# A change to a kernel

A Trainium2 kernel in Tile. Each change is traced through the code before it is run; then its result is given, and at the end why.

## The inputs

From the reference program:

~~~python
D_MODEL = 2048
BATCH = 1
SEQ = 512
DEPTH = 2
N_MIXERS = 2
N_ATTN_LAYERS = (DEPTH + 1) // 2
N_RWKV_LAYERS = DEPTH // 2
N_VRES_LAYERS = max(N_RWKV_LAYERS - 1, 0)
DA_HEAD_DIM = 128
DA_VALUE_DIM = 2 * DA_HEAD_DIM
DA_HEADS = D_MODEL // DA_VALUE_DIM
DA_WIDTH = DA_HEADS * DA_VALUE_DIM
DA_IN_COLS = 4 * DA_WIDTH
ROPE_THETA = 10000.0
Q_BLOCK = 128
RW_HEAD_DIM = 64
RW_HEADS = D_MODEL // RW_HEAD_DIM
RW_WIDTH = RW_HEADS * RW_HEAD_DIM
DECAY_RANK = max(32, int(round(1.8 * D_MODEL ** 0.5 / 32)) * 32)
ICLR_RANK = max(32, int(round(1.8 * D_MODEL ** 0.5 / 32)) * 32)
VRES_RANK = max(32, int(round(1.3 * D_MODEL ** 0.5 / 32)) * 32)
RW_IN_COLS = 4 * RW_WIDTH + DECAY_RANK + ICLR_RANK
RW_SPLITS = [RW_WIDTH, 2 * RW_WIDTH, 3 * RW_WIDTH, 4 * RW_WIDTH, 4 * RW_WIDTH + DECAY_RANK]
GN_EPS = 64e-5
NORM_EPS = 1e-6
kernel_name = "hybrid_diffattn_rwkv7_interleaved"
F32 = jnp.float32
~~~

The reference program's inputs, by name, type and shape:

~~~text
x: float32 [1, 512, 2048]
positions: int32 [1, 512]
norm_w: float32 [2, 2048]
da_w_in: float32 [1, 2048, 8192]
da_q_gain: float32 [1, 128]
da_k_gain: float32 [1, 128]
da_lam_q1: float32 [1, 128]
da_lam_k1: float32 [1, 128]
da_lam_q2: float32 [1, 128]
da_lam_k2: float32 [1, 128]
da_subln_w: float32 [1, 256]
da_w_out: float32 [1, 2048, 2048]
rw_w_in: float32 [1, 2048, 8384]
rw_mu: float32 [1, 8384]
rw_w0: float32 [1, 2048]
rw_decay_up: float32 [1, 96, 2048]
rw_a0: float32 [1, 2048]
rw_iclr_up: float32 [1, 96, 2048]
rw_k_k: float32 [1, 2048]
rw_k_a: float32 [1, 2048]
rw_r_k: float32 [1, 32, 64]
rw_gn_w: float32 [1, 2048]
rw_gn_b: float32 [1, 2048]
rw_w_out: float32 [1, 2048, 2048]
rw_vres_down: float32 [0, 2048, 64]
rw_vres_mu: float32 [0, 64]
rw_v0: float32 [0, 2048]
rw_vres_up: float32 [0, 64, 2048]
~~~

## The kernel

This version passes the check below. Parts that the changes do not touch are left out, as marked.

~~~python
import math
from contextlib import ExitStack
import numpy as np
import concourse.bacc as _bacc
import concourse.bass as bass
import concourse.tile as tile
from concourse import mybir
from concourse._compat import with_exitstack
from concourse.bass_utils import run_bass_kernel_spmd
from concourse.masks import make_identity
F32 = mybir.dt.float32
F32R = mybir.dt.float32r
# ... lines 13 to 19 left out
P = 128
D = 2048
T = 512
KT = D // P
# ... lines 24 to 30 left out
AHEAD, SCAN, SOLVE = 2000, 3000, 4000
def ahead(offset):
    def deco(f):
        def g_(g, *a, **k):
            with g.tc.high_priority(offset=offset):
# ... lines 36 to 52 left out
def load_w(g, raw, part, k0, ks, queue=None):
    w, c = part
    with g.tc.issue_after(g.last) if g.last and not queue else ExitStack():
        ld = (queue or g.nc.sync).dma_start(out=raw[:, ks.start : ks.stop], in_=w[c][:, k0 + ks.start : k0 + ks.stop])
    g.last = ld.ins if g.last and not queue else g.last
    return ld.ins
def add_w(g, raw, part, k0):
    w, c = part
    return g.nc.gpsimd.dma_start(out=raw[:], in_=w[c][:, k0 : k0 + KG], accum_op=ALU.add).ins
@urgent
def split_w(g, parts, kg, cols, k0, raw=None, fine=False, turn=None):
# ... lines 64 to 71 left out
    for ks in [slice(k, k + 1) for k in range(kg)] if fine else [slice(0, kg)]:
        k = k0 + ks.start
        with ExitStack() as after:
            for ins in g.made[-1] if turn and g.made else ():
                after.enter_context(g.tc.issue_after(ins))
            a = nc.scalar.copy(hi[:, ks], raw[:, ks])
            d = nc.vector.tensor_sub(lo[:, ks], raw[:, ks], hi[:, ks].bitcast(F32))
        if turn:
            turn(ks.stop - ks.start, a.ins, d.ins)
# ... lines 81 to 91 left out
class Chain:
# ... lines 93 to 95 left out
    def step(self, g):
        with g.tc.high_priority(offset=SCAN):
            self.wait = next(self.steps, None)
        for on, done in enumerate((g.state, g.copied)):
            if done and g.later and g.later[0][0] == on:
                with g.tc.issue_after(done.ins):
                    g.later.pop(0)[1]()
        g.state = g.copied = None
        if self.wait is None:
            g.chains.remove(self)
    def finish(self, g):
        while self.wait is not None:
            with g.tc.issue_after(g.m.ins):
                self.step(g)
def tick(g, m):
    g.m = m
    if g.chains:
        c = g.chains[0]
        c.wait -= 1
        if c.wait <= 0:
            with g.tc.issue_after(m.ins):
                c.step(g)
def unit_tok(g, aH, aL, parts, cols, npp=NT, more=None, late=True, turn=None, behind=None):
# ... lines 119 to 123 left out
    for k0 in range(0, KT, KG):
# ... lines 125 to 129 left out
        for i, (k, t) in enumerate(order):
# ... lines 131 to 134 left out
            with g.tc.issue_after(behind) if behind and not m else ExitStack():
# ... lines 136 to 192 left out
def copy_out(g, dst, ps):
    with g.tc.high_priority(offset=AHEAD):
        for d, p in zip(dst, ps):
            m = g.nc.scalar.copy(d, p[:])
    return m.ins
# ... lines 198 to 240 left out
def head_vg(g, h, vg, G):
# ... lines 242 to 252 left out
    g.gated = ta.ins, gd.ins
    return V, VL, G
def attention(g, h, qkT, qkL, sq, V, VL, G, gap, rows=None, keys=()):
# ... lines 256 to 309 left out
    def turn_y(t):
# ... lines 311 to 335 left out
        for c, (hh, hl) in enumerate(last):
            nc.scalar.activation(hh[:, ts], pv[:, c], AF.Copy, scale=g.subw[:, c : c + 1])
            g.rowsplit = nc.vector.scalar_tensor_tensor(hl[:, ts], pv[:, c], g.subw[:, c : c + 1],
                                                        hh[:, ts].bitcast(F32), ALU.mult, ALU.subtract).ins
    for i in range(NT + 3):
# ... lines 341 to 344 left out
        if i < NT + 2:
            yield 12
# ... lines 347 to 354 left out
        if i == 0 and keys:
            yield 7
            turn_qk(*keys[0])
            yield 9
            turn_qk(*keys[1], "pc")
            yield max(gap - 28, 6)
        else:
            yield gap - 12
    if rows is not None:
        rows += last
def split_row(g, yr):
# ... lines 366 to 369 left out
    g.rowsplit = nc.vector.tensor_sub(hl[:], yr, hh[:].bitcast(F32)).ins
    return hh, hl
def split_rows(g, src, tags, bufs, n=KT, late=KT, behind=()):
    out = []
    for k in range(n):
        yr = g.work.tile([P, T], F32, name="yr", tag=tags[k % len(tags)], bufs=bufs)
        g.nc.sync.dma_start(out=yr[:], in_=src[k * P : (k + 1) * P, :])
        with ExitStack() as after:
            for ins in behind if k >= late else ():
                after.enter_context(g.tc.issue_after(ins))
# ... lines 380 to 383 left out
def input_sums(g, pairs, late):
# ... lines 385 to 410 left out
    for k in range(NH4):
        (a, b), (c, d) = [(pairs[k][:, i, 0:256], pairs[k][:, i, 256:512]) for i in range(2)]
        if late:
            with g.tc.high_priority(offset=SCAN if k < 2 else 0):
# ... lines 415 to 428 left out
def take(g, acc, ps, op=ALU.add, of=None):
    with g.tc.high_priority(offset=SCAN):
        for a, p, o in zip(acc, ps, of or acc):
            g.nc.vector.tensor_tensor(out=a, in0=o, in1=p[:], op=op)
def unit_head(g, aps, h, t1s, sq, turned):
# ... lines 434 to 442 left out
    def load(i, k0, parts):
        pool, tag, bufs = (g.work, "Te", 1) if i == N - 1 else (g.wraw, "wraw", 3)
        raw = pool.tile([P, KG, 512], F32, name="wraw", tag=tag, bufs=bufs)
        g.loaded = load_w(g, raw, parts, k0 + i * KG, slice(0, KG))
        return raw
    def split(raw):
# ... lines 449 to 453 left out
    def products(out, lhs, raw, start=False, end=False):
        wt = split(raw)
# ... lines 456 to 464 left out
    def all_groups(out, lhs, raw, start=False, end=False, then=None, also=None):
        added = None
        for i in range(N):
# ... lines 468 to 472 left out
            for x, k0, n in adds:
                with g.tc.issue_after(added) if added else ExitStack():
                    added = add_w(g, x, k0[0], k0[1] + n * KG)
    def s4(out, keep, start=False, end=False):
        def raw(i):
            keep.append(load(i, NH4, c2))
            if last and i == 0:
                g.reloaded = g.loaded
# ... lines 481 to 531 left out
class Rows:
    def __init__(self, pairs, i):
        self.pairs, self.i = pairs, i
    def __getitem__(self, k):
        return self.pairs[k][self.i]
NS = 6
PLACES = {"11": (0, 0), "12": (0, 1), "21": (1, 0), "22": (1, 1)}
def sum_forms(g, src, i, rows, homes):
    nc = g.nc
    for r, k0 in zip(rows, (i * KG, NS + i * KG)):
        if isinstance(src, list):
            for k in range(KG):
                with g.tc.issue_after(g.rowsplit):
                    nc.vector.tensor_add(r[:, k], *(x[:].bitcast(F32) for x in src[k0 + k]))
        else:
            with g.tc.issue_after(g.begun):
# ... lines 548 to 550 left out
    for nm, o, x, y, op in (("S1", d, b, d, ALU.subtract), ("S3", b, a, b, ALU.subtract),
                            ("S2", d, d, a, ALU.subtract), ("S4", c, c, d, ALU.add)):
        with g.tc.issue_after(g.rowsplit):
# ... lines 554 to 569 left out
def seven(g, w, load, rows, sums, c1, c2, acc, Ts, banks, done, begin=None):
# ... lines 571 to 592 left out
    def take(nm, ps, op=ALU.add):
        with g.tc.high_priority(offset=SCAN):
# ... lines 595 to 655 left out
def layer0(g, aps):
    nc, tc = g.nc, g.tc
    lx = ExitStack()
    g.lc = lx.enter_context(tc.tile_pool(name="lc0", bufs=1))
    with ExitStack() as cx:
        g.work = cx.enter_context(tc.tile_pool(name="work", bufs=2))
        t1_tile = lambda: g.work.tile([P, 512], F32, name="t1", tag="t1", bufs=4)
        pairs = [g.work.tile([P, 2, T], F32, name="pair", tag=tag, bufs=1)
                 for tag in ("acc1", "G", "V", "VL", "Ta", "Tb", "Tc", "Td")]
        xT = [p[:, i] for i in range(2) for p in pairs]
        ss = g.const.tile([P, NT], F32, name="ss0")
        def load_x(k, n):
            for k in range(k, k + n):
                with tc.issue_after(g.last) if g.last else ExitStack():
                    g.last = nc.sync.dma_start(out=xT[k], in_=aps["xT"][:, k]).ins
# ... lines 671 to 673 left out
        def warm_up(n, m=None):
            for _ in range(n):
                with tc.issue_after(m) if m else ExitStack():
                    m = nc.tensor.matmul(warm[:, :P], g.ident[:], g.ident[:], start=True, stop=True).ins
            return m
        with tc.high_priority(offset=AHEAD):
            g.first += [(g.wraw.tile([P, 2, 512], F32, name="wraw", tag="wraw"), i == 0) for i in range(3)]
            g.prm_a = g.const.tile([P, 32], F32, name="norms")
            first = nc.scalar.dma_start(out=xT[0], in_=aps["xT"][:, 0]).ins
            with tc.issue_after(first):
                first = nc.scalar.dma_start(out=g.prm_a[:], in_=aps["norm_w"]).ins
# ... lines 685 to 688 left out
            with tc.issue_after(first):
# ... lines 690 to 699 left out
        def turn(n, a, d):
            for k in range(len(g.hH), len(g.hH) + n):
                with tc.high_priority(offset=AHEAD), tc.issue_after(a), tc.issue_after(d):
# ... lines 703 to 708 left out
        for cb, tags in enumerate((("qkL",), ("sA2",), ("sC2",), ("qkL",))):
            n = NT // len(tags)
            xs = []
            for i, tag in enumerate(tags):
                xr = g.work.tile([P, n, 512], F32, name=f"x{cb}", tag=tag, bufs=1)
                with tc.issue_after(g.made[(7, 10, 15, 15)[cb]][0]):
# ... lines 715 to 717 left out
            for t in range(NT):
                junk = g.work.tile([P, 512], F32, name="junkx", tag="al", bufs=1)
                with tc.issue_after(g.made[12 + t][0] if cb == 0 else copied):
                    nc.scalar.activation(junk[:], xs[t], AF.Square, accum_out=sc[:, t, cb : cb + 1])
        nc.vector.reduce_sum(ss[:], sc[:], AX.X)
        nc.vector.tensor_scalar(ss[:], ss[:], 1.0 / D, EPS, ALU.mult, ALU.add)
# ... lines 724 to 729 left out
        masked = nc.gpsimd.affine_select(out=g.mask[:], in_=g.mask[:], compare_op=ALU.is_ge, fill=NEG,
                                base=(NT - 1) * P, pattern=[[-1, T]], channel_multiplier=1).ins
        with tc.issue_after(g.made[9][0]), tc.issue_after(g.made[9][1]):
            with tc.issue_after(masked):
                rope_tables(g, aps)
        with tc.issue_after(copied), tc.issue_after(g.made[-1][1]), tc.issue_after(masked):
# ... lines 736 to 738 left out
        with tc.issue_after(g.made[9][1]):
            nc.vector.tensor_scalar(g.subw[:], g.subw[:], 0.5 * (1.0 - LAMBDA_INIT), None, ALU.mult)
        before = None
        for h in range(NH):
# ... lines 743 to 747 left out
            def keys(n, t1s=t1s, qkT=qkT):
                for t in range(n):
                    turn_qk(g, t1s, *qkT, t)
                    if t < n - 1:
                        yield 20
# ... lines 753 to 755 left out
            else:
# ... lines 757 to 759 left out
                input_sums(g, pairs, False)
# ... lines 761 to 767 left out
                input_sums(g, pairs, True)
# ... lines 769 to 775 left out
        for k in range(KT - 2):
            rows.append([g.hp.tile([P, T], F32R, name=n, tag=n) for n in ("hH", "hL")])
            for x, d in zip(rows[k], g.ys):
                with tc.issue_after(g.reloaded):
                    loaded = nc.sync.dma_start(out=x[:].bitcast(F32), in_=d[k * P : (k + 1) * P, :]).ins
# ... lines 781 to 787 left out
        def new_x(cb):
            xq = g.work.tile([P, NT, 512], F32, name="xq", tag=("sA", "sB", "qkL", "qkT")[cb], bufs=1)
            with tc.issue_after(loaded):
# ... lines 791 to 794 left out
        def store_x(cb, t):
            xr = xs[cb][:, t, :]
            junk = g.work.tile([P, 512], F32, name="junkx", tag="a", bufs=1)
            with tc.high_priority(offset=SCAN if cb > 1 else 0):
# ... lines 799 to 836 left out
        def normalise(half):
            with tc.high_priority(offset=SOLVE if half.start else 0):
                nc.vector.reduce_sum(ss[:, half], g.ssx[:, half], AX.X)
                nc.vector.tensor_scalar(ss[:, half], ss[:, half], 1.0 / D, EPS, ALU.mult, ALU.add)
# ... lines 841 to 844 left out
        def more_h(n, m):
            for k in range(len(g.hH), min(n, KT)):
                xq, c0 = xs[k // 4], k % 4 * P
                ps = g.ps.tile([P, 512], F32, name="xT", tag="pa", bufs=2)
                for t in range(NT):
                    if c0 == 0 and t >= 2:
                        scale(k // 4, t)
                    with tc.issue_after(m.ins) if m else ExitStack():
                        nc.tensor.transpose(ps[:, t * P : (t + 1) * P], xq[:, t, c0 : c0 + P], g.ident[:])
                with tc.high_priority(offset=AHEAD):
                    make_h(g, ps[:], KT + k)
        def half_h(k, half, m, bank=(g.ps, "pa", 2)):
            ps = bank[0].tile([P, 512], F32, name="xT", tag=bank[1], bufs=bank[2])
            for i in range(2):
                xq, c0 = xs[(k + i) // 4], (k + i) % 4 * P
                for t in range(2):
# ... lines 861 to 863 left out
                    with tc.issue_after(m.ins) if m else ExitStack():
                        nc.tensor.transpose(ps[:, at : at + P], xq[:, tt, c0 : c0 + P], g.ident[:])
            for i in range(2):
                with tc.high_priority(offset=AHEAD if half else SOLVE):
# ... lines 868 to 908 left out
def make_h(g, ps, col, k=None, half=None):
# ... lines 910 to 918 left out
    return m.ins, d.ins
# ... lines 920 to 951 left out
C = 64
NC_ = T // C
HALF = 32
# ... lines 955 to 958 left out
def rwkv_consts(g, aps):
# ... lines 960 to 963 left out
    with g.tc.issue_after(g.made[-1][0]):
        for t, n in ((pb, "rw_cols"), (g.mu, "rw_mu_cols"), (g.mut, "rw_mu_lora")):
            nc.scalar.dma_start(out=t[:], in_=aps[n])
    yield 10
    g.omu = c.tile([P, 64], F32, name="omu")
    g.omut = c.tile([RK, 2], F32, name="omut")
    with g.tc.issue_after(g.gated[1]):
# ... lines 971 to 983 left out
        nc.vector.tensor_copy(o[C:], g.prm[second][C:])
        g.prm[nm] = o
    yield 8
def rwkv_masks(g):
    nc, c = g.nc, g.lc
    g.rmask = c.tile([P, NC_, C], BF16, name="rmask")
    nc.gpsimd.memset(g.rmask[:], 1.0)
    nc.gpsimd.memset(g.rmask[:, :, 0:1], 0.0)
    g.TT = [c.tile([P, NC_, 2, C], F32, name=f"TT{i}") for i in range(2)]
    for TT in g.TT:
        nc.gpsimd.memset(TT[:], 0.0)
    g.hdec = c.tile([P, 1], F32, name="hdec")
    nc.gpsimd.memset(g.hdec[:], -0.5 * DECAY)
    bones = g.work.tile([P, P], F32, name="bones", tag="X", bufs=1)
    nc.gpsimd.memset(bones[:], 0.0)
    nc.gpsimd.memset(bones[0:C, 0:C], 1.0)
    nc.gpsimd.memset(bones[C:P, C:P], 1.0)
    g.ones = c.tile([P, P], F32R, name="ones")
    nc.vector.tensor_copy(g.ones[:], bones[:])
LAG = 2
class Pair:
    pass
def mus(g, i, j):
    n = i * 16 + j
    return g.mu[:, n : n + 1], g.omu[:, n : n + 1]
def sum_channels(g, out, ones, x):
    h, l = x
    g.nc.tensor.matmul(out, ones, h[:], start=True, stop=False)
    g.nc.tensor.matmul(out, ones, l[:], start=False, stop=True)
def stage1(g, j, k, up):
    nc, w = g.nc, g.work
    p = Pair()
    col = lambda n: g.prm[n][:, j : j + 1]
    ch = lambda ap: ap.rearrange("p (c t) -> p c t", c=NC_)
    th = []
    for i, nm in enumerate(("hw0", "ha0")):
        (uH, uL), (xH, xL) = up, g.dwda[i]
        ps = g.ps.tile([P, 512], F32, name="pt", tag="pb", bufs=2)
        mm3(nc, ps[:], uH[:, i, :], uL[:, i, :], xH[:], xL[:], True, True)
        o = w.tile([P, T], F32, name=f"th{i}", tag=f"th{i}", bufs=1)
        nc.scalar.activation(o[:], ps[:], AF.Tanh, bias=col(nm), scale=0.5)
        th.append(o)
    lw, tha = th
    nc.scalar.activation(lw[:], lw[:], AF.Identity, bias=g.hdec[:], scale=-0.5 * DECAY)
    l = w.tile([P, NC_, C], F32, name="l", tag="l", bufs=1)
    m = g.small.tile([P, NC_], F32, name="m", tag="m", bufs=3)
    p.E = w.tile([P, NC_, C + 1], F32, name="E", tag="E", bufs=1)
    p.gam = g.small.tile([P, NC_], F32, name="gam", tag="gam", bufs=3)
    p.AR = w.tile([P, NC_, 2, C], F32, name="AR", tag="AR", bufs=3)
    p.BK = w.tile([P, NC_, 2, C], F32, name="BK", tag="BK", bufs=1)
    p.f = w.tile([P, T], F32, name="f", tag="f", bufs=1)
    def decays():
        nc.vector.tensor_tensor_scan(l[:].rearrange("p c t -> p (c t)"), g.rmask[:].rearrange("p c t -> p (c t)"),
                                     lw[:], 0.0, ALU.mult, ALU.add)
        nc.vector.tensor_scalar(m[:], l[:, :, C - 1], 0.5, None, ALU.mult)
        nc.vector.tensor_sub(l[:], l[:], m[:, :, None].to_broadcast([P, NC_, C]))
    def exponentials():
        nc.scalar.activation(p.E[:, :, 0], m[:], AF.Exp, scale=-1.0)
        nc.scalar.activation(p.E[:, :, 1:], l[:], AF.Exp)
        nc.scalar.activation(l[:], l[:], AF.Exp, scale=-1.0)
        nc.scalar.activation(p.f[:], tha[:], AF.Identity, bias=col("omka"), scale=col("hka"))
    def queries():
        nc.vector.tensor_mul(p.f[:], p.f[:], k[:])
        nc.vector.scalar_tensor_tensor(p.AR[:, :, 0, :], ch(k[:]), col("nkk"), p.E[:, :, 0:C], ALU.mult, ALU.mult)
        nc.vector.tensor_mul(l[:], ch(k[:]), l[:])
    def scales():
        for i in range(2):
            nc.scalar.activation(p.BK[:, :, i, :], ch(tha[:]), AF.Identity, bias=col(f"bk_b{i}"),
                                 scale=col(f"bk_s{i}"))
    def keys():
        nc.vector.tensor_mul(p.BK[:], p.BK[:], l[:, :, None, :].to_broadcast([P, NC_, 2, C]))
        p.k2 = w.tile([P, T], F32, name="k2", tag="k2", bufs=1)
        nc.scalar.activation(p.k2[:], k[:], AF.Square, scale=col("kk"))
        nc.vector.tensor_add(p.gam[:, 0 : NC_ - 1], m[:, 0 : NC_ - 1], m[:, 1:NC_])
        nc.scalar.activation(p.gam[:, 0 : NC_ - 1], p.gam[:, 0 : NC_ - 1], AF.Exp)
    g.later += [(0, decays), (1, exponentials), (0, queries), (1, scales), (1, keys)]
    return p
def stage2(g, j, r, p):
    nc = g.nc
    while g.later:
# ... lines 1064 to 1072 stand in the diff
    for t in range(NT):
        nc.tensor.matmul(ps[t * 32 : t * 32 + 32, :P], g.ones[:, C - 16 : C + 16].bitcast(F32),
                         p.k2[:, t * P : (t + 1) * P], start=True, stop=True, tile_position=(0, t * 32))
    ss = w.tile([P, P], F32, name="ssl", tag="ssl", bufs=1)
    with g.tc.high_priority(offset=SOLVE):
        nc.scalar.copy(ss[:], ps[:, :P])
        for h in range(2):
            nc.sync.dma_start(
                out=g.ltd[j % 2, :, h, :, HALF, :].rearrange("b (q c) t -> q c b t", q=NT),
                in_=ss[16 * h : P : 32, :].rearrange("q (c b t) -> q c b t", c=2, b=2))
    p.G = w.tile([P, NC_, 2, 2, C], F32, name="G1", tag="G1", bufs=2)
    p.BKT = w.tile([P, NC_, P], F32, name="BKT", tag="BKT", bufs=2)
    halves = []
    for c0, tag in ((0, "pb"), (4, "pc")):
        gp = [g.ps.tile([P, 512], F32, name="gp", tag=tag, bufs=2) for _ in range(2)]
        halves.append((c0, gp))
        for i in range(4):
            for h, r_ in ((0, slice(0, C)), (1, slice(C, P))):
                m = nc.tensor.matmul(gp[h][:, i * P : (i + 1) * P], BK[r_, c0 + i, :, :], p.AR[r_, c0 + i, :, :],
                                     start=True, stop=True)
    if before:
        with g.tc.issue_after(m.ins):
            before.step(g)
    for c0, gp in halves:
        for h in range(2):
            nc.scalar.copy(p.G[:, c0 : c0 + 4, :, h, :], gp[h][:].rearrange("p (u x t) -> p u x t", u=4, x=2))
    with g.tc.high_priority(offset=SOLVE if j == D // P - 1 else 0):
        for half in range(2):
            for h in range(2):
                q0 = h * C + half * HALF
                nc.sync.dma_start(
                    out=g.ltd[j % 2, half, h, :, 0:HALF].rearrange("c s t -> s c t"),
                    in_=p.G[q0 : q0 + HALF, :, 0, h, half * HALF : (half + 1) * HALF])
def mask_gram(g, p, h):
    nc = g.nc
    for r_ in [slice(h * C, h * C + C)]:
        nc.gpsimd.affine_select(out=p.G[r_, :, 0, 1 - h, :], in_=p.G[r_, :, 0, 1 - h, :], compare_op=ALU.is_ge,
                                fill=0.0, base=-1, pattern=[[0, NC_], [1, C]], channel_multiplier=-1)
        nc.gpsimd.affine_select(out=p.G[r_, :, 1], in_=p.G[r_, :, 1], compare_op=ALU.is_ge, fill=0.0, base=0,
                                pattern=[[0, NC_], [0, 2], [1, C]], channel_multiplier=-1)
def turn_keys(g, p, c0):
    nc = g.nc
    ps = g.ps.tile([P, 512], F32, name="pt", tag="pb", bufs=2)
    for i in range(4):
        nc.tensor.transpose(ps[:, i * P : (i + 1) * P], p.BK[:, c0 + i].rearrange("p s t -> p (s t)"), g.ident[:])
    nc.scalar.copy(p.BKT[:, c0 : c0 + 4], ps[:].rearrange("p (c k) -> p c k", c=4))
@ahead(SOLVE)
def t_solve(g, j, p, split):
    nc, w = g.nc, g.work
    NQ = HALF // NG
    LT = w.tile([P, HALF + 1, HALF], F32, name="LT", tag="LT", bufs=1)
    Tm = w.tile([P, NQ, HALF], F32, name="Tm", tag="Tm", bufs=1)
    tmp = w.tile([P, NQ * HALF], F32, name="tmpl", tag="tmpl", bufs=1)
    for i in range(NG):
        ld = nc.gpsimd.dma_start(out=LT[i * 32 : i * 32 + 32], in_=g.ltd[j % 2].rearrange("b h c s t -> (b h c) s t"))
    n2 = LT[:, HALF, :]
    nc.vector.tensor_scalar(n2, n2, 1e-24, None, ALU.max)
    nc.vector.reciprocal(n2, n2)
    nc.gpsimd.memset(Tm[:], 0.0)
    tf = Tm[:].rearrange("p q t -> p (q t)")
    for i in range(NG):
        nc.gpsimd.memset(tf[i * 32 : i * 32 + 32, i :: HALF + NG], 1.0)
    def steps(a, b):
        for i in range(a, b):
            n, s = HALF - 1 - i, i // NG + 1
            tt = tmp[:, : n * s].rearrange("p (a b) -> p a b", a=s)
            nc.vector.scalar_tensor_tensor(tt, LT[:, i : i + 1, i + 1 :].to_broadcast([P, s, n]), n2[:, i : i + 1],
# ... lines 1140 to 1153 stand in the diff
GAP_D, GAP_X, GAP_T = 18, 10, 8
PARTS = 0, 21, 29, HALF - 1
def t_combine(g, j, p, lead):
    nc, w, TT = g.nc, g.work, g.TT[j % 2]
    for h in range(2):
        for half in range(2):
            o, l0 = half * HALF, half * 16 + h * NC_
            g.blocks = nc.sync.dma_start(
                out=TT[h * C + o : h * C + o + HALF, :, h, o : o + HALF],
                in_=g.td[j % 2].rearrange("q (g l) t -> (q g) l t", g=NG)[:, l0 : l0 + NC_, :]).ins
    T1 = w.tile([P, NC_, HALF], F32, name="T1", tag="T1", bufs=1)
    X = w.tile([P, NC_, HALF], F32, name="X", tag="X", bufs=1)
    px = g.ps.tile([P, 512], F32, name="px", tag="pd", bufs=1)
    yield lead
    for h in range(2):
        r_ = slice(h * C, h * C + C)
        with g.tc.issue_after(g.centred) if g.centred else ExitStack():
            nc.vector.transpose(T1[r_], TT[r_, :, h, 0:HALF])
    yield GAP_T
    N = NC_ * HALF
    blocks = [(h, h * C, slice(h * C, h * C + HALF), slice(h * C + HALF, h * C + C)) for h in range(2)]
    for c in range(NC_):
        for h, b0, lo, hi in blocks:
            nc.tensor.matmul(px[hi, c * HALF : (c + 1) * HALF], p.G[lo, c, 0, h, HALF:C], T1[lo, c, :],
                             start=True, stop=True, tile_position=(b0, b0 + HALF))
    for _, _, _, hi in blocks:
        g.lower = nc.scalar.copy(X[hi], px[hi, :N].rearrange("p (c s) -> p c s", c=NC_)).ins
    for h, b0, _, _ in blocks:
        r_ = slice(b0, b0 + C)
        copy = nc.gpsimd.tensor_copy if LAG < j < D // P - 1 else nc.scalar.copy
        copy(p.G[r_, :, 0, h, :], p.AR[r_, :, 0, :])
    yield GAP_X
    for c in range(NC_):
        for h, b0, lo, hi in blocks:
            nc.tensor.matmul(px[lo, N + c * HALF : N + (c + 1) * HALF], X[hi, c, :], TT[hi, c, h, HALF:C],
                             start=True, stop=True, tile_position=(b0 + HALF, b0))
    for h, b0, lo, _ in blocks:
        nc.scalar.copy(TT[lo, :, h, HALF:C], px[lo, N:].rearrange("p (c s) -> p c s", c=NC_))
    yield GAP_T
def stage_v(g, j, p, vps):
    nc, w = g.nc, g.work
    col = lambda n: g.prm[n][:, j : j + 1]
    ps = g.ps.tile([P, 512], F32, name="pt", tag="pd", bufs=1)
    sum_channels(g, ps[:], g.ones[:], p.rfs)
    v = shift_mix(g, vps, P, *mus(g, 2, j), "v", 1)
    p.y = w.tile([P, T], F32, name="y", tag="y", bufs=4)
    with g.tc.high_priority(offset=2 * SOLVE if 0 < j <= LAG else 0):
        nc.vector.tensor_mul(p.y[:], ps[:], v[:])
    nc.scalar.activation(p.y[:], p.y[:], AF.Identity, bias=col("hgb"))
    p.v = v
def turn_values(g, p):
    nc, w, v = g.nc, g.work, p.v
    p.VS = w.tile([P, NC_, 2, C], F32, name="VS", tag="VS", bufs=2)
    ps = g.ps.tile([P, 512], F32, name="pt", tag="pd", bufs=1)
    for t in range(NT):
        nc.tensor.transpose(ps[:, t * P : (t + 1) * P], v[:, t * P : (t + 1) * P], g.ident[:])
    pv = ps[:].rearrange("p (t h n) -> p t h n", t=NT, h=2)
    for h in range(2):
        for par in range(2):
            nc.scalar.copy(p.VS[(1 - h) * C : (2 - h) * C, par : NC_ : 2, h, :], pv[par * C : par * C + C, :, h, :])
def gate(g, j, gps, tag="v", later=None):
    nc, w = g.nc, g.work
    gt = shift_mix(g, gps, P, *mus(g, 3, j), tag, 1)
    th = w.tile([P, T], F32, name="thg", tag="thg", bufs=1)
    nc.scalar.activation(th[:], gt[:], AF.Tanh, scale=0.5)
    def weighted():
        with g.tc.issue_after(g.solved) if later else ExitStack():
            nc.vector.scalar_tensor_tensor(gt[:], th[:], 1.0, gt[:], ALU.add, ALU.mult)
        return gt
    return weighted if later else weighted()
def gated(g, j, p, gt, last=False):
    g.nc.vector.tensor_mul(gt[:], gt[:], p.y[:])
    if last:
        return
    g.nc.gpsimd.dma_start(out=g.yd2[j * P : (j + 1) * P, :], in_=gt[:])
HEADS = ((0, slice(0, C)), (1, slice(C, P)))
def chain(g, j, p, delay, gap, gap_s, others=(), lead=GAP_D - GAP_T):
    def steps():
        yield from t_combine(g, j, p, lead)
        yield from scan_pair(g, j, p, gap, gap_s, dict(others))
    p.chain = Chain(g, steps(), delay)
    return p.chain
def scan_pair(g, j, p, gap, gap_s, others):
    nc, w, VS = g.nc, g.work, p.VS
    both = lambda ap: ap.rearrange("p h n -> p (h n)")
    p.SA = w.tile([P, NC_ - 1, C], F32, name="SA", tag="SA", bufs=1)
    for h, r_ in HEADS:
        g.begun = nc.gpsimd.memset(VS[r_, 0, h, :], 0.0).ins
    for c in range(NC_):
# ... lines 1243 to 1250 left out
        if 0 < c < NC_ - 1:
            Sg = w.tile([P, C], F32, name="Sg", tag="Sg", bufs=2)
            nc.gpsimd.tensor_scalar(Sg[:], p.SA[:, c - 1, :], p.gam[:, c : c + 1], None, ALU.mult)
        yield gap
# ... lines 1255 to 1257 left out
        yield gap
        if c == NC_ - 1:
# ... lines 1260 to 1262 left out
        for h, r_ in HEADS:
            s_ = sm[r_, o + h * C : o + h * C + C]
            if c:
                g.state = nc.vector.scalar_tensor_tensor(VS[r_, c + 1, h, :], s_, p.gam[r_, c : c + 1], Sg[r_, :],
                                                         ALU.mult, ALU.add)
            else:
                nc.vector.tensor_scalar(VS[r_, c + 1, h, :], s_, p.gam[r_, c : c + 1], None, ALU.mult)
        if c in others:
            others[c]()
        yield gap_s
    outputs(g, j, p)
    centre(g, p)
def outputs(g, j, p):
    nc = g.nc
    p.Y = [g.ps.tile([P, 512], F32, name="Y", tag="pc", bufs=2) for _ in range(2)]
    place = lambda h, c: p.Y[h][c % 2 * C : c % 2 * C + C, c // 2 * C : c // 2 * C + C]
    for c in range(NC_):
        for h, _ in HEADS:
            nc.tensor.matmul(place(h, c), p.G[:, c, 1, h, :], p.VS[:, c, h, :], start=c < 2, stop=c == 0,
                             skip_group_check=True)
    for c in range(1, NC_):
        for h, r_ in HEADS:
            nc.tensor.matmul(place(h, c), p.AR[r_, c, 1, :], p.SA[r_, c - 1, :], start=False, stop=True,
                             skip_group_check=True)
def centre(g, p):
    nc, w, Y = g.nc, g.work, p.Y
    s1 = g.small.tile([P, NT, 2], F32, name="s1", tag="s1", bufs=3)
    p.yc = w.tile([P, 2 * NT, C], F32, name="yc", tag="yc", bufs=1)
    for h in range(2):
        yg = Y[h][:, : NT * C].rearrange("p (t n) -> p t n", t=NT)
        nc.vector.reduce_sum(s1[:, :, h], yg, AX.X)
        nc.vector.tensor_scalar(s1[:, :, h], s1[:, :, h], 1.0 / C, None, ALU.mult)
        c = nc.vector.tensor_sub(p.yc[:, h::2, :], yg, s1[:, :, h : h + 1].to_broadcast([P, NT, C]))
    g.centred = c.ins
def group_norm(g, j, p):
    p.chain.finish(g)
    nc, w, yc = g.nc, g.work, p.yc
    NG = 2 * NT
    sq = w.tile([P, NG, C], F32, name="ysq", tag="ysq", bufs=1)
    nc.scalar.activation(sq[:], yc[:], AF.Square)
    var = g.small.tile([P, NG], F32, name="var", tag="var", bufs=3)
    nc.vector.reduce_sum(var[:], sq[:], AX.X)
    nc.vector.tensor_scalar(var[:], var[:], 1.0 / C, GN_EPS, ALU.mult, ALU.add)
    rs = g.small.tile([P, NG], F32, name="rsg", tag="rsg", bufs=3)
    rsqrt(g, rs[:], var[:], NG, "r8")
    nc.vector.tensor_mul(yc[:], yc[:], rs[:, :, None].to_broadcast([P, NG, C]))
def finish_y(g, j, p, bank=("pd", 1)):
    nc, yc = g.nc, p.yc
    ps = g.ps.tile([P, 512], F32, name="pt", tag=bank[0], bufs=bank[1])
    for t in range(NT):
        nc.tensor.transpose(ps[:, t * P : (t + 1) * P], yc[:, 2 * t : 2 * t + 2, :].rearrange("p h n -> p (h n)"),
                            g.ident[:])
    nc.vector.scalar_tensor_tensor(p.y[:], ps[:], g.prm["hgw"][:, j : j + 1], p.y[:], ALU.mult, ALU.add)
def layer1(g, aps):
    nc, tc = g.nc, g.tc
    with ExitStack() as cx:
        g.lc = cx.enter_context(tc.tile_pool(name="lc1", bufs=1))
        g.work = cx.enter_context(tc.tile_pool(name="work1", bufs=2))
        rwkv_masks(g)
        w = g.work
        pairs = []
        def proj(i, j, **k):
            return unit_chan(g, (aps["rw_w_in"], i * KT + j), P, **k)[0]
        def begin(j):
            c0 = j * P
            u = g.wraw.tile([RK, 2, P], F32, name="upw", tag="wraw")
            nc.sync.dma_start(out=u[:, 0, :], in_=aps["rw_decay_up"][0, :, c0 : c0 + P])
            nc.sync.dma_start(out=u[:, 1, :], in_=aps["rw_iclr_up"][0, :, c0 : c0 + P])
            up = split_act(g, u[:], w, "up")
            pairs.append(stage1(g, j, shift_mix(g, proj(1, j), P, *mus(g, 1, j), "k", 1), up))
        def receptances(j):
            ps = proj(0, j)
            with tc.high_priority(offset=2 * SOLVE if 0 < j <= LAG else 0):
                return shift_mix(g, ps, P, *mus(g, 0, j), "r", 1)
        def gate_of(i, tag="v", **k):
            return gate(g, i, proj(3, i, **k), tag)
        weights = []
        def weigh():
            for i, weighted in weights:
                gated(g, i, pairs[i], weighted())
            weights.clear()
        begin(0)
# ... lines 1345 to 1350 stand in the diff
                if j > LAG + 1:
                    others[0] = (0, lambda p=p, i=j - 2: (turn_keys(g, p, 0), finish_y(g, i, pairs[i])))
                elif j > 1:
                    others.append((3, lambda i=j - 2: finish_y(g, i, pairs[i])))
                full = LAG < j < D // P - 1
                if full:
                    others += [(4, lambda p=p: next(p.solve)), (6, lambda p=p: (next(p.solve), weigh()))]
# ... lines 1358 to 1364 stand in the diff
            def behind(m, j=j, p=p, normed=normed):
                if j > 1:
                    pairs[j - 2].chain.finish(g)
                with tc.issue_after(m.ins):
                    gram(g, j, p, j > LAG + 1 and pairs[j - 1].chain)
# ... lines 1370 to 1376 stand in the diff
                    group_norm(g, j - 2, pairs[j - 2])
            stage_v(g, j, p, proj(2, j, behind=(18, behind)))
            if j == 0:
                turn_keys(g, p, 0)
                turn_keys(g, p, 4)
                turn_values(g, p)
            if j == 1:
                first = gate_of(0, "g0")
            if j + 1 < D // P:
                begin(j + 1)
            if j > LAG:
                weights.append((j - LAG, gate(g, j - LAG, proj(3, j - LAG), later=True)))
            if j + 1 < D // P:
                r = receptances(j + 1)
            weigh()
            if j == LAG:
                gated(g, 0, pairs[0], first)
        chain(g, j, p, 24, 5, 5, lead=24)
        gps = proj(3, j - 1)
        group_norm(g, j - 1, pairs[j - 1])
        gts = [gate(g, j - 1, gps)]
        def last_but_one(m):
            with tc.issue_after(m.ins):
                finish_y(g, j - 1, pairs[j - 1], ("pc", 2))
                gated(g, j - 1, pairs[j - 1], gts[0], True)
        gts.append(gate(g, j, proj(3, j, behind=(15, last_but_one)), "E"))
        rows = split_rows(g, g.yd2, ("r", "k", "th0", "th1", "l", "f", "xH", "xL"), 1, j - 1)
        def all_rows(n, _):
            if n >= 4 and len(rows) == KT - 2:
                rows.append(split_row(g, gts[0][:]))
            if n >= KT - 2 and len(rows) == KT - 1:
                group_norm(g, j, p)
                finish_y(g, j, p)
                gated(g, j, p, gts[1], True)
                rows.append(split_row(g, gts[1][:]))
        sums = []
        one = lambda *tags: [(w, t, {"BKT": 2, "VS": 2, "y": 4}.get(t, 1)) for t in tags]
        homes = ({"S1": one("BKT"), "S2": one("BKT"), "S4": one("l", "f"), "S3": one("y", "y")},
                 {"S1": one("VS"), "S2": one("VS"), "S4": one("xH", "xL"), "S3": one("y", "y")},
                 {"S1": one("th0", "th1"), "S2": one("r", "k"), "S4": one("E", "thg"), "S3": one("yc", "v")})
        def all_sums(n, _):
            if n >= 4 * len(sums) + 2 and len(sums) < NS // KG:
                if sums:
                    both = w.tile([P, 2, KG, 512], F32, name="frow", tag="G1", bufs=2)
                    frow = [both[:, i] for i in range(2)]
                else:
                    frow = [w.tile([P, KG, 512], F32, name="frow", tag=t, bufs=1)[:] for t in ("LT", "BK")]
                sums.append(sum_forms(g, g.yd2, len(sums), frow, homes))
        yH, yL = Rows(rows, 0), Rows(rows, 1)
        for cb in range(2):
            cs = slice(cb * 512, (cb + 1) * 512)
            pts = unit_tok(g, yH, yL, (aps["rw_w_out"], cb), 512, 2, more=(all_rows, all_sums)[cb],
                           late=cb == 0)
            for t in range(NT):
                if not cb:
                    xr = w.tile([P, 512], F32, name="xr1", tag=("r", "k", "th0", "th1")[t], bufs=1)
                elif t % 2 == 0:
                    xr = wide = w.tile([P, 2, 512], F32, name="xr1", tag="AR", bufs=3)
                xr = wide[:, t % 2, :] if cb else xr
                with tc.issue_after(g.blocks):
                    nc.sync.dma_start(out=xr[:], in_=g.xd[t * P : (t + 1) * P, cs])
                nc.vector.tensor_add(xr[:], xr[:], pts[t][:])
                nc.scalar.dma_start(out=aps["out"][t * P : (t + 1) * P, cs], in_=xr[:])
        acc = {}
        for nm in ("11", "21", "22", "12"):
            t, c = PLACES[nm]
            a = w.tile([P, 2, 512], F32, name="acc", tag="AR", bufs=3)
            nc.sync.dma_start(out=a[:], in_=g.xd[t * 256 : t * 256 + 256, 1024 + c * 512 : 1536 + c * 512].rearrange(
                "(t p) c -> p t c", p=P))
            acc[nm] = [a[:, i, :] for i in range(2)]
        def done(nm):
            t, c = PLACES[nm]
            for i, a in enumerate(acc[nm]):
                r0 = (2 * t + i) * P
                nc.scalar.dma_start(out=aps["out"][r0 : r0 + P, 1024 + c * 512 : 1536 + c * 512], in_=a)
        def banks(i):
            if i == 0:
                return [g.pp.tile([P, 512], F32, name="pp", tag="pp") for _ in range(2)]
            return [g.ps.tile([P, 512], F32, name="pt", tag=("pb", "pc")[i - 1], bufs=2) for _ in range(2)]
        Ts = [flat(x) for x in g.TT] + [w.tile([P, KG, 512], F32, name="T2", tag="BK", bufs=1)]
# ... lines 1457 to 1460 left out
def body(ctx, tc, nc, aps):
# ... lines 1462 to 1464 left out
    g.chains, g.later, g.state, g.copied = [], [], None, None
# ... lines 1466 to 1472 left out
    g.ys = [dr.tile([D - 256, T], F32, name=f"ys{i}") for i in range(2)]
    g.yd2 = dr.tile([D, T], F32, name="yd2")
    g.xd = aps["x1"] if "x1" in aps else dr.tile([T, D], F32, name="xd")
    g.ltd = dr.tile([2, 2, 2, NC_, HALF + 1, HALF], F32, name="ltd")
    g.td = dr.tile([2, HALF // NG, P, HALF], F32, name="td")
# ... lines 1478 to 1490 left out
def kernel(**inputs):
# ... lines 1492 to 1500 left out
    given["rw_mu_cols"], given["rw_mu_lora"] = columns(mu[: 4 * D]), columns(mu[4 * D :], RK)
    given["da_w_in"] = blocks(given["da_w_in"][0].reshape(D, 2, 2, NH, 256).transpose(0, 3, 1, 2, 4).reshape(D, -1), 512)
    given["rw_w_lora"] = blocks(given["rw_w_in"][0, :, 4 * D :], 2 * RK)
    given["rw_w_in"] = blocks(given["rw_w_in"][0, :, : 4 * D], P)
# ... lines 1505 to 1509 left out
    aps["out"] = nc.dram_tensor("out_0_dram", (T, D), F32, kind="ExternalOutput").ap()
# ... lines 1511 to 1513 left out
    return r.results[0]["out_0_dram"].reshape(1, T, D)
~~~

## The check

Each version is built for the chip and then run in the instruction-level simulator with its race detector on. The run must end, and the outputs must be finite and agree with the reference within bounds. A version can fail by a data race, a semaphore race, a deadlock, NaN or inf, wrong values, a read of memory that it has not written, or a refusal by the build. The simulator fills memory that was never written with NaN and refuses most reads of bytes that still belong to an earlier tile. Tile gives a tile its slot at its first write; tiles of one tag take their slots in the order in which the code first writes them, while other ready work may be reordered; a deadlock over slots is found when the kernel is built.

## Change 1, to the kernel above

~~~diff
--- before.py
+++ after.py
@@ -1064,9 +1064,10 @@
         g.later.pop(0)[1]()
     col = lambda n: g.prm[n][:, j : j + 1]
     with g.tc.high_priority(offset=2 * SOLVE if 0 < j <= LAG else 0):
-        nc.vector.tensor_mul(p.AR[:, :, 1, :], r[:].rearrange("p (c t) -> p c t", c=NC_), p.E[:, :, 1:])
+        scaled = nc.vector.tensor_mul(p.AR[:, :, 1, :], r[:].rearrange("p (c t) -> p c t", c=NC_), p.E[:, :, 1:])
     nc.vector.scalar_tensor_tensor(r[:], r[:], col("hrk"), p.f[:], ALU.mult, ALU.mult)
     p.rf = r
+    return scaled
 def gram(g, j, p, before):
     nc, w, BK = g.nc, g.work, p.BK
     ps = g.ps.tile([P, 512], F32, name="pt", tag="pa", bufs=1)
@@ -1140,14 +1141,13 @@
                                            Tm[:, 0:s, i : i + 1].to_broadcast([P, s, n]), ALU.mult, ALU.mult)
             nc.vector.tensor_add(Tm[:, 0:s, i + 1 :], Tm[:, 0:s, i + 1 :], tt)
     def parts():
-        for a, b in zip(PARTS, PARTS[1:]):
-            with g.tc.high_priority(offset=SOLVE), g.tc.issue_after(g.state.ins) if a and split else ExitStack():
+        for a, b in zip(split, split[1:]):
+            with g.tc.high_priority(offset=SOLVE), g.tc.issue_after(g.state.ins) if a else ExitStack():
                 steps(a, b)
                 if b == HALF - 1:
                     g.solved = nc.vector.tensor_mul(Tm[:], Tm[:], n2[:, None, :].to_broadcast([P, NQ, HALF])).ins
                     nc.sync.dma_start(out=g.td[j % 2].rearrange("q l t -> l q t"), in_=Tm[:])
-            if split:
-                yield
+            yield
     p.solve = parts()
     next(p.solve, None)
     return ld.ins
@@ -1345,6 +1345,10 @@
         r = receptances(0)
         for j in range(D // P):
             p = pairs[j]
+            if j == 1:
+                g.state = stage2(g, j, r, p)
+                next(pairs[0].solve)
+                g.state = None
             if j:
                 others = [(0, lambda p=p: turn_keys(g, p, 0)), (1, lambda p=p: turn_keys(g, p, 4)),
                           (2, lambda p=p: turn_values(g, p))]
@@ -1358,7 +1362,8 @@
                 gaps = ((6, 8) if j > LAG + 1 else (5, 6)) if full else (4, 4) if j > LAG else (4, 5)
                 leads = {1: 64, LAG: 18, LAG + 1: 42}
                 chain(g, j - 1, pairs[j - 1], 5, *gaps, others, leads.get(j, GAP_D - GAP_T)).step(g)
-            stage2(g, j, r, p)
+            if j != 1:
+                stage2(g, j, r, p)
             normed = j > LAG + 1 and pairs[j - 2].chain.wait is None
             if normed:
                 group_norm(g, j - 2, pairs[j - 2])
@@ -1370,7 +1375,7 @@
                 with tc.issue_after(g.lower) if normed else ExitStack():
                     p.rfs = split_act(g, p.rf[:], w, "x")
                 mask_gram(g, p, 0)
-                loaded = t_solve(g, j, p, LAG < j < D // P - 1)
+                loaded = t_solve(g, j, p, (0, 19, HALF - 1) if j == 0 else PARTS if LAG < j < D // P - 1 else (0, HALF - 1))
                 with tc.issue_after(loaded):
                     mask_gram(g, p, 1)
                 if j > 1 and not normed:
~~~

### Trace

1. Hunks, in the diff's order.
 - `stage2` names its `tensor_mul` into `p.AR[:, :, 1, :]` as `scaled` and returns it. No buffer changes.
 - `parts()` iterates over `split`, now a tuple of boundaries. `issue_after(g.state.ins)` depends on `a` alone, and the `yield` is unconditional. Buffers: `LT`, `Tm`, `tmp` (tags LT, Tm, tmpl, bufs=1) and DRAM `g.td[j % 2]`.
 - At `j == 1`, before the chain of pair 0 is made: `g.state = stage2(g, 1, r, p)`, `next(pairs[0].solve)`, `g.state = None`.
 - The later `stage2` call is skipped for j == 1.
 - `t_solve` receives `(0, 19, 31)` for j == 0, `PARTS` for j in 3..14, and `(0, 31)` for j in 1, 2, 15.

2. Return values. `scaled` is bound inside the `with`, which always runs its body, and is returned after it. `stage2` carries no decorator in the printed lines. The handle has `.ins`, as other vector handles show: `g.rowsplit = nc.vector.tensor_sub(...).ins`. The j != 1 callers discard the value. The instruction and its operands are unchanged, so operand legality does not arise anew.

3. The generator by hand. NS steps are i = 0..30, since HALF - 1 = 31.
 - j = 0: `split` = (0, 19, 31), pairs (0,19), (19,31). `next(p.solve, None)` in `t_solve` enters (0,19); a = 0 gives `ExitStack()`; b = 19, so no scale and no DMA; it yields. One `next` later runs (19,31) with a = 19; b = 31 == HALF - 1, so `g.solved` is set, `Tm` is scaled and `td[0]` is written; it yields again, so no StopIteration.
 - j = 1, 2, 15: one pair (0,31), everything emitted inside `t_solve`, then a yield at which the generator rests for ever. Does anyone resume it? Only `next(p.solve)` under `full`, which is `LAG < j < D // P - 1`, i.e. 3..14. No.
 - j = 8: PARTS = 0, 21, 29, 31. The first part is emitted in `t_solve` during iteration 8. Who resumes it? `others` built in iteration 8 binds `p = pairs[8]`, whose solve must exist when slots 4 and 6 fire. The printed order of chain steps against `t_solve` is the same as before, and both `next` calls still yield after (21,29) and (29,31). The generator for these j is the same sequence as with the old true flag.
 The old unsplit case walked 0..21..29..31 in one go; (0,31) emits the same instructions in the same order.

4. Is `g.state` non-None whenever `a` is non-zero? For j in 3..14 the callbacks are at c = 4 and c = 6 in `scan_pair`, directly after `g.state = nc.vector.scalar_tensor_tensor(VS[r_, c + 1, h, :], ...)` under `if c:`. For j = 0, `g.state` has just been set from `stage2`. So `.ins` always has an object.

5. Does the deferred half precede its consumer? `t_combine(0)` reads `g.td[j % 2]` by DMA into TT in its first step, before `yield lead`. That first step is triggered by `chain(g, j - 1, pairs[j - 1], ...).step(g)` in iteration 1, further down than the inserted block. So the write of `td[0]` is traced first, and Tile sees a plain read-after-write on a DRAM tile. Had the block stood below the chain, the DMA would have read unwritten DRAM; it stands above. Lines 1478 on, where `dr` may be finished, are left out, but `td` is the tile the kernel already passes through here.
 Values: steps 19..30 read columns of `LT`, `Tm` and `n2`, a view `LT[:, HALF, :]` already clamped and inverted in `t_solve(0)`. These are the same bytes, provided nothing else takes the slots.

6. Slots of LT, Tm, tmpl: bufs=1 each. Pair 0's last access now comes at the top of iteration 1. The next tile of these tags is in `t_solve(1)`, called in `behind` during `proj(2, 1, ...)`, later in iteration 1. Other printed uses of LT (`frow`) come after the loop. So no tile of these tags is first written in between, and the release of pair 0's tiles rests only on earlier-traced work. `ltd[0]` is not rewritten until `gram(2)`.

7. Moving `stage2(1)` ahead of the chain's first step. It begins `while g.later:` and pops all five of pair 1's callbacks: decays, exponentials, queries, scales, keys. So `p.E` and `p.AR[:, :, 0]` are traced before the `tensor_mul`. Were any of these formerly popped by the chain's first step? `step` pops only if `g.state` or `g.copied` is set; both start as None in `body` and no chain ran in iteration 0. So the order among them is unchanged. Are `p` and `r` ready? `begin(1)` and `r = receptances(1)` ran at the end of iteration 0, so `pairs[1]` exists and r is pair 1's.
 Tags first written here: E, l and f (bufs=1) reuse pair 0's; E and f are last read in `stage2(0)`, l in keys(0). BK (bufs=1): pair 0's readers are `gram(0)` and the two `turn_keys` under `if j == 0`. k2: read by `gram(0)`. AR has 3 slots, pairs 0 and 1 use two. None waits on `t_combine(0)`.

8. Can the new order edge close a cycle? `issue_after` binds the deferred DVE steps behind `scaled(1)`. That one needs r(1), E(1) and AR(1), which come from projections, DVE scans and ScalarE Exp traced in iteration 0 or in `stage2(1)`. Does any of that need `td[0]`, `TT[0]` or the scaled `Tm`? Their only consumers are the store of the scaled `Tm` into `td[0]`, and what is in `t_combine(0)` and beyond, all traced later. `g.solved` is first used by `gate(..., later=True)` at j > LAG. All edges point forward in the text, and step 7 shows that each slot's release does too. The store of `Tm` is on the sync queue, and waits for the scale as a data dependency.
 The edge carries no semaphore; does it hide a data dependency? `scaled` writes AR(1), reads r and E; the steps touch LT, Tm, tmp. They share nothing. Between the steps themselves Tile adds the waits, which the Trainium skill says a VectorE read after its own write needs.

9. Why `g.state = None` matters: left set, the chain's first step would test `if done and g.later`; `g.later` is empty by then and the step clears it anyway. Harmless both ways.

10. `g.later` in `stage2(0)` and j ≥ 2: unchanged, guarded by `if j != 1`, so `stage2` runs once per j. `gram(1)` reads `p.AR` and `p.k2` after it, as does `split_act(g, p.rf[:], ...)` with `p.rf` set.

11. Weighing. No fault followed to its end. The riskiest new access is the read of `td[0]` by `t_combine(0)` after a solve finished one iteration later; it is closed by `next(pairs[0].solve)` standing above `chain(g, j - 1, ...).step(g)`. What remains is a slot effect through the left-out shift and split helpers, which the printed lines do not suggest. The forecast is a pass.

Verdict before the run: it passes the check (chance of passing: 90 in 100).

### Result

The version passed the check. It also gave the right result on a Trainium2 chip.

## Why change 1 passed

A near version produced NaN or inf:

~~~text
NonfiniteError: td_80 has 8192 nan elements, 100%
~~~

From that version to this one:

~~~diff
--- before.py
+++ after.py
@@ -1346,4 +1346,8 @@
         for j in range(D // P):
             p = pairs[j]
+            if j == 1:
+                g.state = stage2(g, j, r, p)
+                next(pairs[0].solve)
+                g.state = None
             if j:
                 others = [(0, lambda p=p: turn_keys(g, p, 0)), (1, lambda p=p: turn_keys(g, p, 4)),
@@ -1359,9 +1363,6 @@
                 leads = {1: 64, LAG: 18, LAG + 1: 42}
                 chain(g, j - 1, pairs[j - 1], 5, *gaps, others, leads.get(j, GAP_D - GAP_T)).step(g)
-            scaled = stage2(g, j, r, p)
-            if j == 1:
-                g.state = scaled
-                next(pairs[0].solve)
-                g.state = None
+            if j != 1:
+                stage2(g, j, r, p)
             normed = j > LAG + 1 and pairs[j - 2].chain.wait is None
             if normed:
~~~

The weak spot is the deferred second part of pair 0's solve, steps 19 to 30, which ends in `nc.sync.dma_start(out=g.td[j % 2]...` . Its reader is the first piece of `t_combine(0)`, run by `chain(g, j - 1, pairs[j - 1], ...).step(g)` in iteration 1. `next(pairs[0].solve)` now stands above that line, so the store is traced first and Tile orders the read behind it. `stage2` had to move up as well, because its `scaled` instruction is the `g.state` that the second part is placed behind.

The near version ran `stage2` and that `next` below the chain's first step. The read of `td[0]` was then traced before any write, and nothing could make it wait. The message `td_80 has 8192 nan elements, 100%` fits: one of the four loads of `t_combine` takes `HALF` rows, `NC_` columns and `HALF` values, 32 × 8 × 32 = 8192, all of it DRAM never written. Which of the four it was is not named; likely the first. The rule comes from the code's trace order and from the message.

The trace in hindsight. The forecast was right. Step 5 decided it, and also foresaw the near version: "Had the block stood below the chain, the DMA would have read unwritten DRAM". The message bears that out. One wording is false: step 3, "NS steps are i = 0..30"; `NS = 6` in the code, and the steps number 31, `HALF - 1`. The boundaries it then ran, (0,19) and (19,31), are right. The result settles the doubts of steps 6 to 8 over slots and a cycle for this build, and the left-out helpers that step 11 leaned on; the chip run gave the right result too.

To carry over. When a producer is split into a generator whose last part stores to DRAM, check that the `next` that emits the store is traced before the first call that emits the load, including a chain's opening step.
